# Cross-attention output projection moved to split high/low float32r matmuls for three of the four heads, with the buffers, semaphores and expert-weight loads that this needs

A Trainium2 kernel in raw Bass, reviewed for correctness before it was run.

## The reference

~~~python
import jax
import jax.numpy as jnp
from jax import lax
import numpy as np
D_MODEL = 2048
BATCH = 1
SEQ = 512
DEPTH = 1
CHUNK = 64
WINDOW = 128
WIN_CHUNKS = WINDOW // CHUNK
HEAD_DIM = 64
ATTN_WIDTH = D_MODEL // 2
N_Q_HEADS = ATTN_WIDTH // HEAD_DIM
N_KV_HEADS = 2
Q_PER_KV = N_Q_HEADS // N_KV_HEADS
KV_WIDTH = N_KV_HEADS * HEAD_DIM
POOL_WIDTH = D_MODEL - ATTN_WIDTH
POOL_WINDOWS = (2, 4, 8, 16)
N_POOL_GROUPS = len(POOL_WINDOWS)
POOL_GROUP = POOL_WIDTH // N_POOL_GROUPS
MIX_WIDTH = ATTN_WIDTH + POOL_WIDTH
MIX_IN = ATTN_WIDTH + 2 * KV_WIDTH + POOL_WIDTH
N_MEM = 256
X_HEADS = 4
X_HEAD_DIM = 128
X_WIDTH = X_HEADS * X_HEAD_DIM
N_GROUPS = 4
EXPERTS_PER_GROUP = 8
N_EXPERTS = N_GROUPS * EXPERTS_PER_GROUP
TOP_K = 2
D_FF_EXPERT = D_MODEL // 4
MOE_BLOCK = 128
EPS = 1e-6
NEG_INF = -1e30
kernel_name = "hybrid_swa_pool_memxattn_hmoe"
def rmsnorm(x, g):
    x32 = x.astype(jnp.float32)
    y = x32 * lax.rsqrt(jnp.mean(x32 * x32, axis=-1, keepdims=True) + EPS)
    return (y * g.astype(jnp.float32)).astype(x.dtype)
def alibi_slopes(n):
    return 2.0 ** (-8.0 * jnp.arange(1, n + 1, dtype=jnp.float32) / n)
def chunk_shift(t, n):
    if n == 0:
        return t
    pad = [(0, 0)] * t.ndim
    pad[1] = (n, 0)
    return jnp.pad(t, pad)[:, : t.shape[1]]
def sliding_window_attention(q, k, v, q_g, k_g, sinks):
    B, S, _ = q.shape
    nc = S // CHUNK
    q = rmsnorm(q.reshape(B, S, N_Q_HEADS, HEAD_DIM), q_g)
    k = rmsnorm(k.reshape(B, S, N_KV_HEADS, HEAD_DIM), k_g)
    v = v.reshape(B, S, N_KV_HEADS, HEAD_DIM)
    qc = q.reshape(B, nc, CHUNK, N_KV_HEADS, Q_PER_KV, HEAD_DIM)
    kc = k.reshape(B, nc, CHUNK, N_KV_HEADS, HEAD_DIM)
    vc = v.reshape(B, nc, CHUNK, N_KV_HEADS, HEAD_DIM)
    kb = jnp.concatenate([chunk_shift(kc, n) for n in range(WIN_CHUNKS - 1, -1, -1)], axis=2)
    vb = jnp.concatenate([chunk_shift(vc, n) for n in range(WIN_CHUNKS - 1, -1, -1)], axis=2)
    scores = jnp.einsum('bcqkgd,bcskd->bkgcqs', qc, kb,
                        preferred_element_type=jnp.float32) * (HEAD_DIM ** -0.5)
    i = jnp.arange(CHUNK)[:, None]
    slot = jnp.arange(WINDOW)[None, :]
    dist = jnp.abs(i + (WINDOW - CHUNK) - slot).astype(jnp.float32)
    slopes = alibi_slopes(N_Q_HEADS).reshape(N_KV_HEADS, Q_PER_KV)
    bias = -slopes[:, :, None, None] * dist
    src_chunk = jnp.arange(nc)[:, None] - (WIN_CHUNKS - 1) + slot // CHUNK
    valid = (src_chunk >= 0)[None, None, None, :, None, :]
    scores = jnp.where(valid, scores + bias[None, :, :, None], NEG_INF)
    sink = sinks.astype(jnp.float32).reshape(N_KV_HEADS, Q_PER_KV)[None, :, :, None, None, None]
    sink = jnp.broadcast_to(sink, scores.shape[:-1] + (1,))
    probs = jax.nn.softmax(jnp.concatenate([scores, sink], axis=-1), axis=-1)[..., :WINDOW]
    out = jnp.einsum('bkgcqs,bcskd->bcqkgd', probs.astype(vb.dtype), vb)
    return out.reshape(B, S, ATTN_WIDTH)
def multiscale_pool(u, pool_w, pool_scale):
    B, S, _ = u.shape
    ug = u.reshape(B, S, N_POOL_GROUPS, POOL_GROUP).astype(jnp.float32)
    cs = jnp.cumsum(ug, axis=1)
    count = jnp.arange(1, S + 1, dtype=jnp.float32)
    outs = []
    for gi, w in enumerate(POOL_WINDOWS):
        c = cs[:, :, gi]
        lag = jnp.pad(c[:, : S - w], ((0, 0), (w, 0), (0, 0)))
        mean = (c - lag) / jnp.minimum(count, float(w))[None, :, None]
        outs.append(mean - ug[:, :, gi])
    d = jnp.stack(outs, axis=2).astype(u.dtype)
    y = jnp.einsum('bsgc,gce->bsge', d, pool_w)
    return y.reshape(B, S, POOL_WIDTH) * pool_scale
def memory_cross_attention(h, mem_n, xq_w, xkv_w, xq_g, xk_g, xo_w):
    B, S, _ = h.shape
    M = mem_n.shape[1]
    q = rmsnorm((h @ xq_w).reshape(B, S, X_HEADS, X_HEAD_DIM), xq_g)
    k, v = jnp.split(mem_n @ xkv_w, 2, axis=-1)
    k = rmsnorm(k.reshape(B, M, X_HEADS, X_HEAD_DIM), xk_g)
    v = v.reshape(B, M, X_HEADS, X_HEAD_DIM)
    s = jnp.einsum('bqhd,bmhd->bhqm', q, k, preferred_element_type=jnp.float32) * (X_HEAD_DIM ** -0.5)
    p = jax.nn.softmax(s, axis=-1).astype(v.dtype)
    o = jnp.einsum('bhqm,bmhd->bqhd', p, v).reshape(B, S, X_WIDTH)
    return o @ xo_w
def hierarchical_moe(h, rg_w, rg_b, re_w, re_b, w_gate, w_up, w_down):
    B, S, D = h.shape
    T = B * S
    ht = h.reshape(T, D)
    g_logits = (ht @ rg_w).astype(jnp.float32) + rg_b.astype(jnp.float32)
    g_prob = jax.nn.softmax(g_logits, axis=-1)
    g_sel = jnp.argmax(g_logits, axis=-1)
    g_gate = jnp.take_along_axis(g_prob, g_sel[:, None], axis=-1)
    e_all = jnp.einsum('td,gde->tge', ht, re_w).astype(jnp.float32) + re_b.astype(jnp.float32)
    e_logits = jnp.take_along_axis(e_all, g_sel[:, None, None], axis=1)[:, 0]
    top_v, top_i = lax.top_k(e_logits, TOP_K)
    gate = g_gate * jax.nn.softmax(top_v, axis=-1)
    eid = g_sel[:, None] * EXPERTS_PER_GROUP + top_i
    A = T * TOP_K
    eid_f = eid.reshape(A).astype(jnp.int32)
    tok_f = jnp.repeat(jnp.arange(T, dtype=jnp.int32), TOP_K)
    gate_f = gate.reshape(A)
    order = jnp.argsort(eid_f)
    eid_s, tok_s, gate_s = eid_f[order], tok_f[order], gate_f[order]
    counts = jnp.bincount(eid_f, length=N_EXPERTS).astype(jnp.int32)
    start = jnp.cumsum(counts) - counts
    padded = (counts + MOE_BLOCK - 1) // MOE_BLOCK * MOE_BLOCK
    pad_end = jnp.cumsum(padded)
    pad_start = pad_end - padded
    dest = pad_start[eid_s] + (jnp.arange(A, dtype=jnp.int32) - start[eid_s])
    P = A + N_EXPERTS * MOE_BLOCK
    n_blocks = P // MOE_BLOCK
    slot_tok = jnp.zeros((P,), jnp.int32).at[dest].set(tok_s)
    slot_gate = jnp.zeros((P,), gate_s.dtype).at[dest].set(gate_s)
    blk_start = jnp.arange(n_blocks, dtype=jnp.int32) * MOE_BLOCK
    blk_expert = jnp.minimum(jnp.searchsorted(pad_end, blk_start, side='right'), N_EXPERTS - 1)
    xs = ht[slot_tok].reshape(n_blocks, MOE_BLOCK, D)
    def expert_block(args):
        xb, e = args
        return (jax.nn.silu(xb @ w_gate[e]) * (xb @ w_up[e])) @ w_down[e]
    ys = lax.map(expert_block, (xs, blk_expert)).reshape(P, D)
    ys = ys * slot_gate[:, None].astype(ys.dtype)
    out = jax.ops.segment_sum(ys, slot_tok, num_segments=T)
    return out.reshape(B, S, D)
def setup_inputs(seed: int = 0) -> dict:
    key = jax.random.key(seed)
    ks = jax.random.split(key, 25)
    f32 = jnp.float32
    nrm = lambda k, shape, scale: jax.random.normal(k, shape, f32) * scale
    gain = lambda k, shape: 1.0 + 0.02 * jax.random.normal(k, shape, f32)
    L = DEPTH
    return {
        "x": nrm(ks[0], (BATCH, SEQ, D_MODEL), 1.0),
        "mem": nrm(ks[1], (BATCH, N_MEM, D_MODEL), 1.0),
        "mix_norm_g": gain(ks[2], (L, D_MODEL)),
        "w_in": nrm(ks[3], (L, D_MODEL, MIX_IN), D_MODEL ** -0.5),
        "q_norm_g": gain(ks[4], (L, HEAD_DIM)),
        "k_norm_g": gain(ks[5], (L, HEAD_DIM)),
        "sink_logits": nrm(ks[6], (L, N_Q_HEADS), 0.5),
        "pool_w": nrm(ks[7], (L, N_POOL_GROUPS, POOL_GROUP, POOL_GROUP), POOL_GROUP ** -0.5),
        "pool_scale": gain(ks[8], (L, POOL_WIDTH)),
        "w_out": nrm(ks[9], (L, MIX_WIDTH, D_MODEL), MIX_WIDTH ** -0.5),
        "xattn_norm_g": gain(ks[10], (L, D_MODEL)),
        "mem_norm_g": gain(ks[11], (L, D_MODEL)),
        "xq_w": nrm(ks[12], (L, D_MODEL, X_WIDTH), D_MODEL ** -0.5),
        "xkv_w": nrm(ks[13], (L, D_MODEL, 2 * X_WIDTH), D_MODEL ** -0.5),
        "xq_norm_g": gain(ks[14], (L, X_HEAD_DIM)),
        "xk_norm_g": gain(ks[15], (L, X_HEAD_DIM)),
        "xo_w": nrm(ks[16], (L, X_WIDTH, D_MODEL), X_WIDTH ** -0.5),
        "ffn_norm_g": gain(ks[17], (L, D_MODEL)),
        "router_group_w": nrm(ks[18], (L, D_MODEL, N_GROUPS), D_MODEL ** -0.5),
        "router_group_b": nrm(ks[19], (L, N_GROUPS), 0.01),
        "router_expert_w": nrm(ks[20], (L, N_GROUPS, D_MODEL, EXPERTS_PER_GROUP), D_MODEL ** -0.5),
        "router_expert_b": nrm(ks[21], (L, N_GROUPS, EXPERTS_PER_GROUP), 0.01),
        "expert_w_gate": nrm(ks[22], (L, N_EXPERTS, D_MODEL, D_FF_EXPERT), D_MODEL ** -0.5),
        "expert_w_up": nrm(ks[23], (L, N_EXPERTS, D_MODEL, D_FF_EXPERT), D_MODEL ** -0.5),
        "expert_w_down": nrm(ks[24], (L, N_EXPERTS, D_FF_EXPERT, D_MODEL), D_FF_EXPERT ** -0.5),
    }
def reference(x, mem, mix_norm_g, w_in, q_norm_g, k_norm_g, sink_logits, pool_w, pool_scale,
              w_out, xattn_norm_g, mem_norm_g, xq_w, xkv_w, xq_norm_g, xk_norm_g, xo_w,
              ffn_norm_g, router_group_w, router_group_b, router_expert_w, router_expert_b,
              expert_w_gate, expert_w_up, expert_w_down):
    for l in range(DEPTH):
        h = rmsnorm(x, mix_norm_g[l])
        proj = h @ w_in[l]
        q, k, v, u = jnp.split(proj, [ATTN_WIDTH, ATTN_WIDTH + KV_WIDTH,
                                      ATTN_WIDTH + 2 * KV_WIDTH], axis=-1)
        a = sliding_window_attention(q, k, v, q_norm_g[l], k_norm_g[l], sink_logits[l])
        p = multiscale_pool(u, pool_w[l], pool_scale[l])
        x = x + jnp.concatenate([a, p], axis=-1) @ w_out[l]
        h = rmsnorm(x, xattn_norm_g[l])
        x = x + memory_cross_attention(h, rmsnorm(mem, mem_norm_g[l]), xq_w[l], xkv_w[l],
                                       xq_norm_g[l], xk_norm_g[l], xo_w[l])
        h = rmsnorm(x, ffn_norm_g[l])
        x = x + hierarchical_moe(h, router_group_w[l], router_group_b[l], router_expert_w[l],
                                 router_expert_b[l], expert_w_gate[l], expert_w_up[l],
                                 expert_w_down[l])
    return x
_drawn_inputs = setup_inputs
def setup_inputs(seed=0):
    import zlib
    import numpy as np
    out = dict(_drawn_inputs(seed))
    spreads = {}
    factors = {'mix_norm_g': 2.712,
     'q_norm_g': 6.319,
     'k_norm_g': 8.0,
     'sink_logits': 3.421,
     'xattn_norm_g': 8.0,
     'mem_norm_g': 5.878,
     'xq_norm_g': 5.533,
     'xk_norm_g': 8.0,
     'router_group_b': 32.384,
     'router_expert_b': 47.192,
     'ffn_norm_g': 8.0}
    for name, (base, spread) in spreads.items():
        noise = np.random.default_rng([zlib.crc32(name.encode()), seed]).standard_normal(out[name].shape)
        drawn = base * np.exp(spread * noise) if base else spread * noise
        out[name] = jnp.asarray(drawn.astype(out[name].dtype))
    for name, factor in factors.items():
        out[name] = (out[name] * factor).astype(out[name].dtype)
    return out
~~~

## The kernel before

This version passed the check below.

Parts that the change does not touch are left out, as marked.

~~~python
from contextlib import ExitStack
import concourse.bass as bass
from concourse import mybir
P = 128
F32 = mybir.dt.float32
I32 = mybir.dt.int32
F32R = mybir.dt.float32r
ALU = mybir.AluOpType
ACT = mybir.ActivationFunctionType
AX = mybir.AxisListType.X
ds = bass.ds
D = 2048
S = 512
NT = S // P
KD = D // P
HD = 64
NH = 16
CHUNK = 64
WIN = 3 * CHUNK
QKV = 1280
NCT = 18
NM = 256
XW = 512
XH = 4
XD = 128
POOLT = 8
NG, EPG = 4, 8
NE = NG * EPG
FF = 512
KF = FF // P
EPS = 1e-6
NEG = -1e30
SLOTS = 64
MORE = -(-S // SLOTS) - 1
NOVER = 2 * ((2 * S // (SLOTS + 1) + 1) // 2)
NBLK = NE + NOVER
TCOL = NBLK + 2
ABSENT = 1024
ROUND = 1.5 * 2.0 ** 29
CHK = 2048
TURN_BANKS = (2, 3, 6, 7)
POOL_BANKS = (4, 6, 7)
SCORE_BANKS = (0, 2, 1, 3)
LAST_BANKS = (6, 2, 0)
NSLOT = 12
EXTRA = 3
NA = 4
NCOL = NG + NE
def hybrid_block(nc, x, mem, mix_norm_g, w_in, q_norm_g, k_norm_g, sink_logits, pool_w, pool_scale,
                 w_out, xattn_norm_g, mem_norm_g, xq_w, xkv_w, xq_norm_g, xk_norm_g, xo_w, ffn_norm_g,
                 router_group_w, router_group_b, router_expert_w, router_expert_b,
                 expert_w_gate, expert_w_up, expert_w_down, out):
    hn_dram = nc.dram_tensor("normed_rows", (S, D), F32, kind="Internal").ap()
    with ExitStack() as ctx:
        def sb(name, shape, dt=F32):
            return ctx.enter_context(nc.sbuf_tensor(name, shape, dt))
        def sem(name):
            return ctx.enter_context(nc.semaphore(name))
        with ExitStack() as shared:
            shared.enter_context(nc.sbuf_tensor("slots_0_1", [P, 2 * CHK], F32))
            in_hi = shared.enter_context(nc.sbuf_tensor("w_in_high", [P, 2, KD // 2, P], F32R))
            in_lo = shared.enter_context(nc.sbuf_tensor("w_in_low", [P, 2, KD // 2, P], F32R))
            att_lo = shared.enter_context(nc.sbuf_tensor("attention_low", [P, KD // 2, S], F32R))
            w_hi = shared.enter_context(nc.sbuf_tensor("weight_high", [P, 4, 2, 512], F32R))
            w_lo = shared.enter_context(nc.sbuf_tensor("weight_low", [P, 4, 2, 512], F32R))
        ring = sb("weight_ring", [P, NSLOT * CHK])
        with nc.sbuf_tensor("normed_low", [P, NT, KD, P], F32R) as h_lo:
            pass
        X = sb("residual", [P, NT, D])
        with nc.sbuf_tensor("mix_high", [P, KD, S], F32R) as mix_hi:
            pass
        with ExitStack() as shared:
            shared.enter_context(nc.sbuf_tensor("below_last_y_low", [P, 6144], F32))
            last_lo = shared.enter_context(nc.sbuf_tensor("last_y_low", [P, 4, 512], F32R))
        H = sb("transposed_acts", [P, KD, S])
        with ExitStack() as shared:
            shared.enter_context(nc.sbuf_tensor("below_y", [P, D], F32))
            last_hi = shared.enter_context(nc.sbuf_tensor("last_y_high", [P, 4, 512], F32R))
            y_hi = shared.enter_context(nc.sbuf_tensor("y_high", [P, 4, 512], F32R))
            spread = shared.enter_context(nc.sbuf_tensor("spread", [P, S], F32R))
            shared.enter_context(nc.sbuf_tensor("ramp_of_tokens", [P, S], F32))
            last_spread = shared.enter_context(nc.sbuf_tensor("last_spread", [P, S], F32R))
        with nc.sbuf_tensor("pool_low", [P, KD // 2, S], F32R) as pool_lo:
            pass
        PB = sb("proj_buffer", [P, NCT * S])
        with ExitStack() as shared:
            tri_r = shared.enter_context(nc.sbuf_tensor("lower_triangle", [P, P], F32R))
            ones_r = shared.enter_context(nc.sbuf_tensor("ones_rounded", [P, P], F32R))
            M_r = shared.enter_context(nc.sbuf_tensor("picks_of_token", [P, NT + 1, NE], F32R))
            P_r = shared.enter_context(nc.sbuf_tensor("slot_of_pick", [P, 2 * NT, SLOTS], F32R))
            shared.enter_context(nc.sbuf_tensor("below_block_tokens", [P, 96], F32))
            Bv_r = shared.enter_context(nc.sbuf_tensor("block_tokens", [P, 2 * NT, TCOL], F32R))
        with nc.sbuf_tensor("y_low", [P, 4, 512], F32R) as y_lo:
# ... lines 94 to 99 left out
        NGR = 4 * KD + POOLT + 4
# ... lines 101 to 113 left out
        ps = ctx.enter_context(nc.psum_tensor("ps", [P, 8, 512], F32))
        def slot(s):
            return ring[:, s * CHK:(s + 1) * CHK]
        hs = PB[:, 0:2 * D].rearrange("p (b d) -> p b d", b=2)
        proj = PB[:, :].rearrange("p (c s) -> p c s", s=S)
        qx = PB[:, 4096:6144].rearrange("p (h s) -> p h s", s=S)
        SX = PB[:, 6144:8192].rearrange("p (b n) -> p b n", b=2)
# ... lines 121 to 126 left out
        L = vx[:, :, :].rearrange("p m n -> p (m n)")[:, 512:512 + NT * (NG + 1) * EPG].rearrange("p (t c) -> p t c", t=NT)
# ... lines 128 to 133 left out
        PTX = slot(7)[:, 0:1024]
        qn = slot(7)[:, 1024:1536].rearrange("p (h n) -> p h n", n=XD)
        junk = slot(7)[:, 1536:2048]
        xsT = Hf[:, 0:KD * P].rearrange("p (k n) -> p k n", n=P)
        extra = [[PB[:, 2048:4096]], [Hf[:, 4096:6144]], [Hf[:, 6144:8192]], [Hf[:, 3072:4096], PB[:, 7168:8192]]]
# ... lines 139 to 141 left out
        gu = Hf[:, 2560:2560 + FF]
        scr = ring[:, NA * CHK:NSLOT * CHK]
        memx = scr[:, 0:4096].rearrange("p (t d) -> p t d", t=2)
        memT = scr[:, 4096:8192].rearrange("p (k m) -> p k m", m=NM)
        sqm = scr[:, 8192:9216]
        rtm = scr[:, 9216:10240]
        bias = scr[:, 0:3072].rearrange("p (h n) -> p h n", n=WIN)
        Ssb = scr[:, 3072:4608].rearrange("p (h n) -> p h n", n=WIN)
        Spair = scr[:, 3072:4608].rearrange("p (j n) -> p j n", n=2 * WIN)
        PT = scr[:, 4608:6144].rearrange("p (j n) -> p j n", n=384)
        sq = scr[:, 6144:7168].rearrange("p (b n) -> p b n", b=2)
        rt = scr[:, 7168:8192].rearrange("p (b n) -> p b n", b=2)
        kdup = scr[:, 8192:9344].rearrange("p (g n) -> p g n", g=2)
        vA = scr[:, 9344:9856].rearrange("p (t c) -> p t c", t=NT)
        ramp = scr[:, 9856:9920].rearrange("p (g n) -> p g n", g=4)
        cnt16 = scr[:, 9920:9936]
        wsum = scr[:, 10240:11296].rearrange("p (b n) -> p b n", b=2)
        vTp = scr[:, 11296:11872]
        a_raw = scr[:, 12288:16384].rearrange("p (k s) -> p k s", s=S)
        dist = PB[:, 5120:5120 + WIN]
        mask = PB[:, 5376:5376 + WIN]
        G_MIX, G_XAT, G_MEM, G_FFN = 0, KD, 2 * KD, 3 * KD
        G_POOL = 4 * KD
        G_Q, G_K, G_XQ, G_XK = (G_POOL + POOLT + j for j in range(4))
        landed = [sem(f"landed{s}") for s in range(NSLOT)]
        used = sem("chunks_used")
        extra_in = sem("extra_in")
        first_up_in = sem("first_up_in")
        first_used = sem("first_halves_used")
        mem_in = [sem("mem_in0"), sem("mem_in1")]
        x_in = [sem(f"x_in{t}") for t in range(NT)]
        gain_in = sem("gain_in")
        small_in = sem("small_in")
        consts = sem("consts")
        eps_set = sem("eps_set")
        gain_turned = sem("gain_turned")
        gains = sem("gains")
# ... lines 179 to 234 left out
        xq_done = sem("xq_done")
        xq_sq = sem("xq_sq")
        xq_root = sem("xq_root")
        q_scaled = sem("q_scaled")
        q_turned = sem("q_turned")
        qx_ready = sem("qx_ready")
        xs_done = sem("xscores_done")
        xmax_done = sem("xmax_done")
        xexp_done = sem("xexp_done")
        xp_ready = sem("xprobs_ready")
        xp_turned = sem("xprobs_turned")
        xpt_dve = sem("xpt_dve")
        xpt_act = sem("xpt_act")
        xo_part = sem("xo_part")
        oT_ready = sem("oT_ready")
        logits_done = sem("logits_done")
        gmax_done = sem("gmax_done")
        gexp_done = sem("gexp_done")
        logits_ready = sem("logits_ready")
        logits_padded = sem("logits_padded")
        top_done = sem("top_done")
        texp_done = sem("texp_done")
        rounded_ready = sem("rounded_consts_ready")
        picks = sem("picks")
        ranks = sem("ranks")
        slot_onehot = sem("slot_onehot")
        block_onehot = sem("block_onehot")
        gates_onehot = sem("gates_onehot")
        tokens_done = sem("table_tokens_done")
        gates_done = sem("table_gates_done")
        first_ids = sem("first_ids")
# ... lines 266 to 293 left out
        OUT_ORDER = (2, 3, 0, 1)
# ... lines 295 to 297 left out
        SEQ_K = len(early)
        SEQ_Q = SEQ_K + 1
        SEQ_V = SEQ_Q + 8
        SEQ_U = SEQ_V + 1
        for n, ct in enumerate([8] + list(range(8)) + list(range(9, NCT))):
            early.append((n % 2, w_in_v[:, :, ct * P:(ct + 1) * P], P))
        HALVES_IN = 2 * NCT
        SEQ_POOL = len(early)
        early.append((0, pool_v, 256))
        SEQ_OUT = len(early)
# ... lines 308 to 310 left out
        SEQ_XQ = len(early)
        for c in range(4):
            early.append((c, xq_v[:, 4 * c:4 * c + 4, :], XW))
        SEQ_XO = len(early)
        for c in range(4):
            early.append((8 + c, xo_v[:, c:c + 1, :], D))
        UE = SEQ_XO - 1
# ... lines 318 to 321 left out
        def wait_past(eng, semaphore, value):
            if not isinstance(value, int) or value > 0:
                eng.wait_ge(semaphore, value)
        def chunk(n, width):
            return slot(early[n][0]).rearrange("p (k n) -> p k n", n=width)
        def chunk_landed(eng, n):
            eng.wait_ge(landed[early[n][0]], 16 * (loads_before[n] + 1))
        rq = {}
# ... lines 330 to 353 left out
        WINDOW = (((0, WIN, 0),), ((0, CHUNK, P), (CHUNK, P, 0)))
# ... lines 355 to 366 left out
        def unit(u):
            return ring[:, unit_slot(u) * CHK:(unit_slot(u) + 2) * CHK]
        grow = PB[0:NGR, 8192:8192 + P]
        @block.sync
        def _(sp):
# ... lines 372 to 379 left out
            for n, (s, src, width) in enumerate(early):
                if n in (2, 3):
                    for t in range(2 * n - 4, 2 * n - 2):
                        sp.dma_start(X[:, t, :], x[0, t * P:(t + 1) * P, :]).then_inc(x_in[t], 16)
                if n == SEQ_OUT + 1:
                    sp.wait_ge(halves_used, HALVES_IN)
                if n == SEQ_OUT + 3:
                    for t in range(NT):
                        sp.dma_start(X[:, t, :], x[0, t * P:(t + 1) * P, :]).then_inc(x_again, 16)
                if n == SEQ_XO:
                    sp.wait_ge(halves_used, HALVES_IN + 32)
                last = [m for m in range(n) if early[m][0] == s]
                if last:
                    sp.wait_ge(used, last[-1] + 1)
                sp.dma_start(slot(s).rearrange("p (k n) -> p k n", n=width), src).then_inc(landed[s], 16)
            for u in range(6):
                if u == 1:
                    sp.wait_ge(used, SEQ_XQ + 2)
                if u == 2:
                    sp.wait_ge(xq_done, NT)
                if u == 3:
                    sp.wait_ge(o_done, 28)
                    sp.wait_ge(parts_done, 32)
                sp.dma_start(unit(u), expert_unit(1 if u == 3 else 0, u)).then_inc(landed[unit_slot(u)], 16)
            def load_extra(j):
                at = j % 2 * CHK
                for buf in extra[j]:
                    n = buf.shape[1]
                    sp.dma_start(buf, expert_unit(EXTRA, j // 2)[:, at:at + n]).then_inc(extra_in, 16)
                    at += n
            sp.wait_ge(hn_stored[1], 32)
            sp.wait_ge(h_turned, 56)
            load_extra(0)
            sp.wait_ge(logits_done, 1)
            load_extra(1)
            load_extra(2)
# ... lines 416 to 456 left out
        def _(pool):
# ... lines 458 to 483 left out
            for i in range(4 * NT):
                t, b = i // 4, i % 4
                pool.wait_ge(h_hi_ready, i + 1)
                g.tensor_tensor(h_lo[:, t, 4 * b:4 * b + 4, :], whole[:, i % 2, :].rearrange("p (k n) -> p k n", n=P),
                                mix_hi[:, 4 * b:4 * b + 4, t * P:(t + 1) * P].bitcast(F32),
                                ALU.subtract).then_inc(h_lo_ready, 1)
            pool.wait_ge(kx_ready, 2)
            pool.wait_ge(used, 8)
# ... lines 492 to 494 left out
            g.iota(cnt16, pattern=[[1, 16]], base=1, channel_multiplier=0,
                   allow_small_or_imprecise_dtypes=True).then_inc(ramp_in, 1)
            link(g.iota(mask, pattern=[[-1, WIN]], base=CHUNK, channel_multiplier=1,
                        allow_small_or_imprecise_dtypes=True))
# ... lines 499 to 524 left out
            for i in range(8):
# ... lines 526 to 537 left out
                link(g.tensor_scalar(wsum[:, c, 16:528], wsum[:, c, 16:528], 1.0 / w, None, ALU.mult))
                g.tensor_tensor(u, wsum[:, c, 16:528], u, ALU.subtract).then_inc(d_ready, 1)
                pool.wait_ge(d_ready, i + 1)
            pool.wait_ge(used, SEQ_POOL + 1)
# ... lines 542 to 553 left out
            g.memset(hs[:, 0, :], 0.0).then_inc(xs_clear, 1)
            pool.wait_ge(xo_part, NT)
            g.memset(L[:, :, :], NEG).then_inc(logits_padded, 1)
            pool.wait_ge(xs_clear, 1)
            pool.wait_ge(hn_stored[1], 32)
            xs = hs[:, 0, :]
            def gather(pair):
# ... lines 561 to 565 left out
                else:
                    wait_past(pool, xs_turned, turned_)
                    g.tensor_copy(cols[:, 0:1], tokf[:, ds(column, 1)]).then_inc(idx_copied, 1)
                    pool.wait_ge(table_ready, 1)
                    pool.wait_ge(idx_copied, copied)
                g.indirect_dma_start(out=xs, out_offset=None, in_=hn_dram,
                                     in_offset=bass.IndirectOffsetOnAxis(ap=cols[:, 0:1], axis=0),
                                     bounds_check=S - 1, oob_is_err=False).then_inc(gathered, 16)
            gather(0)
            pool.wait_ge(table_ready, 1)
            g.iota(tramp, pattern=[[1, S]], base=0, channel_multiplier=0,
                   allow_small_or_imprecise_dtypes=True).then_inc(tramp_ready, 1)
            gather(1)
            with pool.Fori(2, NE // 2 + 1) as it:
# ... lines 580 to 587 left out
        def _(act):
# ... lines 589 to 623 left out
            def rows_high(t):
                for i in range(4 * t, 4 * t + 4):
                    b = i % 4
                    act.wait_ge(hT_ready, 8 + i + 1)
                    a.activation(mix_hi[:, 4 * b:4 * b + 4, t * P:(t + 1) * P],
                                 whole[:, i % 2, :].rearrange("p (k n) -> p k n", n=P), ACT.Copy).then_inc(h_hi_ready, 1)
            rows_high(0)
            rows_high(1)
# ... lines 632 to 640 left out
            def tile_high(v, half):
# ... lines 642 to 648 left out
                a.activation(in_hi[:, half], slot(s).rearrange("p (k n) -> p k n", n=P)[:, 8 * half:8 * half + 8, :],
                             ACT.Copy).then_inc(w_hi_ready, 1)
            def squares(n):
                act.wait_ge(halves_used, n * 2 + 2)
# ... lines 653 to 664 left out
            for m in range(2):
                a.activation(vx[:, m, :], ps[:, 6 + m, :], ACT.Copy).then_inc(vx_ready, 1)
            act.wait_ge(kx_ready, 2)
            tile_high(2, 0)
# ... lines 669 to 677 left out
            act.wait_ge(halves_used, 20)
            a.activation(vTp[:, CHUNK:CHUNK + S], ps[:, 5, :], ACT.Copy).then_inc(v_copied, 1)
            tile_high(21, 1)
            act.wait_ge(v_turned, 2)
            a.activation(vA[:, :, :], ps[:, 6, :].rearrange("p (t c) -> p t c", t=NT), ACT.Copy).then_inc(v_ready, 1)
            def exps(i):
                act.wait_ge(max_done, 2 * i + 2)
# ... lines 685 to 688 left out
            def u_copy(i):
                act.wait_ge(halves_used, 2 * i + 22)
                a.activation(proj[:, 10 + i, :], ps[:, 4 + i % 2 * 2, :], ACT.Copy).then_inc(u_ready, 1)
            def pt_copies(i):
                for j in (1, 3):
                    act.wait_ge(pt_turned, 4 * i + j + 1)
                    a.activation(PT[:, j, :], ps[:, j, 0:384], ACT.Copy).then_inc(pt_act, 1)
            exps(0)
            tile_high(22, 0)
# ... lines 698 to 718 left out
            def attention_high(i):
                t, g = i // 2, i % 2
                act.wait_ge(a_ready, i + 1)
                part = (slice(4 * g, 4 * g + 4), slice(t * P, (t + 1) * P))
                a.activation(mix_hi[:, part[0], part[1]], a_raw[:, part[0], part[1]], ACT.Copy).then_inc(att_hi_ready, 1)
            def weights_high(u):
                n = SEQ_OUT + u // 2
# ... lines 726 to 729 left out
                a.activation(w_hi[:, (u + 2) % 4], chunk(n, 512)[:, 2 * (u % 2):2 * (u % 2) + 2, :],
                             ACT.Copy).then_inc(w_hi_ready, 1)
            pool_high(0)
            pool_high(1)
# ... lines 734 to 743 left out
            pool_high(6)
            attention_high(2)
            pool_high(7)
            act.wait_ge(pv_done, 8)
            weights_high(2)
            weights_high(3)
            for i in range(3, 8):
                attention_high(i)
            for u in range(4, 8 * 4):
                weights_high(u)
                if u % 8 == 4 and u > 8:
                    squares_of(u // 8 - 1)
            for t in range(NT):
                square_of(3, t)
                root_of(6 + t)
            def query_squares(t):
                act.wait_ge(xq_done, t + 1)
                if t > 0:
                    act.wait_ge(parts_done, 16 + 4 * max(t - 2, 0))
                for h in range(XH):
                    a.activation(junk[:, h * XD:(h + 1) * XD], ps[:, 4 + t % 2, h * XD:(h + 1) * XD], ACT.Square,
                                 accum_out=qstat[:, 0, t, h:h + 1]).then_inc(xq_sq, 1)
                act.wait_ge(xq_sq, XH * t + XH)
                a.activation(qstat[:, 1, t, :], qstat[:, 0, t, :], ACT.Sqrt, bias=eps[:, 0:1],
                             scale=1.0 / XD).then_inc(xq_root, 1)
            def xexps(t):
                act.wait_ge(xmax_done, t + 1)
                for h in range(XH):
                    c = (t % 2) * 4 + h
                    a.activation(SX[:, t % 2, h * NM:(h + 1) * NM],
                                 ps[:, 6 + h // 2, (h % 2) * NM:(h % 2 + 1) * NM], ACT.Exp,
                                 bias=sm[:, 1, c:c + 1], scale=XD ** -0.5,
                                 accum_out=sm[:, 2, c:c + 1]).then_inc(xexp_done, 1)
            def probs_out(t):
                act.wait_ge(xp_turned, 2 * t + 1)
                a.activation(PTX[:, 0:512], ps[:, 6, :], ACT.Copy).then_inc(xpt_act, 1)
            def cross_squares(t):
                for n in range(4):
# ... lines 782 to 785 left out
            def scaled_rows(t):
                act.wait_ge(rstd_done, 10 + t + 1)
                if t < 2:
                    act.wait_ge(h_turned, 40)
                else:
                    act.wait_ge(h_turned, 4 * (t + 9))
                    act.wait_ge(hn_stored[t % 2], 16)
                for m in range(4):
                    k = 4 * ((m + 2) % 4)
                    a.activation(hs[:, t % 2, :].rearrange("q (k p) -> q k p", p=P)[:, k:k + 4, :],
                                 X[:, t, :].rearrange("q (p k) -> q k p", k=KD)[:, k:k + 4, :], ACT.Copy,
                                 scale=stat[:, 2, 10 + t:11 + t]).then_inc(rows_ready, 1)
            query_squares(0)
            query_squares(1)
            xexps(0)
            query_squares(2)
            probs_out(0)
            xexps(1)
            cross_squares(0)
            probs_out(1)
            xexps(2)
            root_of(10)
            scaled_rows(0)
            query_squares(3)
            probs_out(2)
            xexps(3)
            cross_squares(1)
            probs_out(3)
            root_of(11)
            scaled_rows(1)
            cross_squares(2)
            root_of(12)
            scaled_rows(2)
            act.wait_ge(tri_ready, 1)
            act.wait_ge(xs_done, NT)
            a.activation(tri_r[:, :], tri, ACT.Copy).then_inc(rounded_ready, 1)
            a.activation(ones_r[:, :], ones[:, :], ACT.Copy).then_inc(rounded_ready, 1)
            a.activation(M_r[:, NT, :], io[:, 0:NE], ACT.Copy, scale=0.0).then_inc(rounded_ready, 1)
            cross_squares(3)
            root_of(13)
            scaled_rows(3)
            a.activation(sm[:, 4, 0:1], eps[:, 0:1], ACT.Exp)
            act.wait_ge(gmax_done, 1)
            a.activation(rq["eg"], rq["gs"], ACT.Exp).then_inc(gexp_done, 1)
            act.wait_ge(top_done, 1)
            a.activation(rq["et"], rq["dt"], ACT.Exp).then_inc(texp_done, 1)
            def block_act(b, par, high=y_hi):
                act.wait_ge(used, b * 6 + (UE + 4))
                a.activation(gu.rearrange("q (f p) -> q f p", p=P), ps[:, 0, :].rearrange("q (p f) -> q f p", f=KF),
                             ACT.Copy).then_inc(gu_copied, 1)
                act.wait_ge(gu_turned, b + 1)
                wait_past(act, act_ready, b)
# ... lines 838 to 840 left out
                for side in range(2):
                    rows = slice(side * SLOTS, (side + 1) * SLOTS)
                    a.activation(high[par * SLOTS:(par + 1) * SLOTS, 2 * side:2 * side + 2, :], ps[rows, 4:6, :], ACT.Copy,
                                 scale=gate[rows, ds(b, 1)]).then_inc(y_act, 1)
# ... lines 845 to 861 left out
        def _(dve):
# ... lines 863 to 923 left out
            def cut_tile(v_, s, half):
                raw = slot(s).rearrange("p (k n) -> p k n", n=P)[:, 8 * half:8 * half + 8, :]
                dve.wait_ge(w_hi_ready, v_ + 1)
                if v_ >= 2:
                    dve.wait_ge(halves_used, v_ - 1)
                v.tensor_tensor(in_lo[:, half], raw, in_hi[:, half].bitcast(F32), ALU.subtract).then_inc(w_lo_ready, 1)
            for v_ in range(3):
                cut_tile(v_, v_ // 2 % 2, v_ % 2)
# ... lines 932 to 974 left out
            def softmax_top(i):
# ... lines 976 to 992 left out
                v.tensor_scalar(sm[:, 1, :], sm[:, 0, :], -1.0, None, ALU.mult).then_inc(max_done, 1)
                v.tensor_tensor(smv[:, 3], sinks, smv[:, 0], ALU.subtract).then_inc(max_done, 1)
            def softmax_divide(i):
                dve.wait_ge(exp_done, 9 * i + 9)
# ... lines 997 to 1028 left out
            def pool_low(m):
                dve.wait_ge(pool_hi_ready, m + 1)
                v.scalar_tensor_tensor(out=pool_lo[:, m, :], in0=ps[:, POOL_BANKS[m % 3], :],
                                       scalar=gT[:, G_POOL + m:G_POOL + m + 1], in1=mix_hi[:, 8 + m, :].bitcast(F32),
                                       op0=ALU.mult, op1=ALU.subtract).then_inc(pool_lo_ready, 1)
            def attention_low(i):
                t, g = i // 2, i % 2
                dve.wait_ge(att_hi_ready, i + 1)
                part = (slice(4 * g, 4 * g + 4), slice(t * P, (t + 1) * P))
                v.tensor_tensor(att_lo[:, part[0], part[1]], a_raw[:, part[0], part[1]],
                                mix_hi[:, part[0], part[1]].bitcast(F32), ALU.subtract).then_inc(att_lo_ready, 1)
            def cut_weights(u):
                raw = chunk(SEQ_OUT + u // 2, 512)[:, 2 * (u % 2):2 * (u % 2) + 2, :]
                dve.wait_ge(w_hi_ready, HALVES_IN + u + 1)
                if u >= 4:
                    dve.wait_ge(halves_used, HALVES_IN + u - 3)
                v.tensor_tensor(w_lo[:, (u + 2) % 4], raw, w_hi[:, (u + 2) % 4].bitcast(F32), ALU.subtract).then_inc(w_lo_ready, 1)
            def add_part(n, t):
                if t < 3:
# ... lines 1048 to 1077 left out
            def scale_rows(t):
                T = 6 + t
# ... lines 1080 to 1086 left out
            def query_scaled(t):
# ... lines 1088 to 1091 left out
                v.tensor_tensor(qn, ps[:, 4 + t % 2, :].rearrange("p (h n) -> p h n", n=XD),
                                wide(qstat[:, 2, t, :].unsqueeze(2), P, XH, XD), ALU.mult).then_inc(q_scaled, 1)
            def query_out(t):
                dve.wait_ge(q_turned, t + 1)
                v.tensor_scalar(qx[:, :, t * P:(t + 1) * P], ps[:, 2, :].rearrange("p (h n) -> p h n", n=P),
                                gT[:, G_XQ:G_XQ + 1], None, ALU.mult).then_inc(qx_ready, 1)
            def xmax(t):
                c = slice(4 * (t % 2), 4 * (t % 2) + 4)
                dve.wait_ge(xs_done, t + 1)
                link(v.tensor_reduce(sm[:, 0, c], ps[:, 6:8, :].rearrange("p b (h n) -> p (b h) n", n=NM), AX, ALU.max))
                v.tensor_scalar(sm[:, 1, c], sm[:, 0, c], -(XD ** -0.5), None, ALU.mult).then_inc(xmax_done, 1)
            def xnorm(t):
                c = slice(4 * (t % 2), 4 * (t % 2) + 4)
                dve.wait_ge(xexp_done, 4 * t + 4)
                link(v.reciprocal(sm[:, 5, c], sm[:, 2, c]))
                sx = SX[:, t % 2, :].rearrange("p (h n) -> p h n", n=NM)
                v.tensor_tensor(sx, sx, wide(sm[:, 5, c].unsqueeze(2), P, XH, NM), ALU.mult).then_inc(xp_ready, 1)
            def probs_out(t):
                dve.wait_ge(xp_turned, 2 * t + 2)
                v.tensor_copy(PTX[:, 512:1024], ps[:, 7, :]).then_inc(xpt_dve, 1)
            def values_out(t):
                dve.wait_ge(xo_part, t + 1)
                v.tensor_copy(H[:, 0:XH, t * P:(t + 1) * P],
                              ps[:, 3, :].rearrange("p (h n) -> p h n", n=P)).then_inc(oT_ready, 1)
            def add_cross(t):
                for n in range(4):
                    dve.wait_ge(o_done, 12 + 4 * t + n + 1)
                    xs_ = X[:, t, n * 512:(n + 1) * 512]
                    v.tensor_tensor(xs_, ps[:, n % 2, :], xs_, ALU.add).then_inc(x_added, 1)
            def row_scale(t):
                dve.wait_ge(root_done, 10 + t + 1)
                v.reciprocal(stat[:, 2, 10 + t:11 + t], stat[:, 1, 10 + t:11 + t]).then_inc(rstd_done, 1)
            def router_turned(t, part):
                for m in part:
                    b = (m + 2) % 4
                    dve.wait_ge(h_turned, (10 + t) * 4 + m + 1)
                    v.tensor_tensor(H[:, 4 * b:4 * b + 4, t * P:(t + 1) * P], ps[:, b, :].rearrange("p (k n) -> p k n", n=P),
                                    wide(gF[:, 4 * b:4 * b + 4].unsqueeze(2), P, 4, P), ALU.mult).then_inc(hT_ready, 1)
            add_part(3, 0)
            scale_rows(0)
            add_part(3, 1)
            scale_rows(1)
            add_part(3, 2)
            turned(6, H, 0, G_XAT)
            scale_rows(2)
            add_part(3, 3)
            turned(7, H, P, G_XAT)
            scale_rows(3)
            turned(8, H, 2 * P, G_XAT)
            turned(9, H, 3 * P, G_XAT)
            query_scaled(0)
            query_out(0)
            query_scaled(1)
            xmax(0)
            xnorm(0)
            probs_out(0)
            query_out(1)
            values_out(0)
            xmax(1)
            query_scaled(2)
            xnorm(1)
            add_cross(0)
            probs_out(1)
            query_out(2)
            values_out(1)
            xmax(2)
            xnorm(2)
# ... lines 1159 to 1215 left out
            v.tensor_tensor(r["gs"], L[:, :, NE:NCOL], wide(r["m1"][:, :, NG].unsqueeze(2), P, NT, NG),
                            ALU.subtract).then_inc(gmax_done, 1)
            for k in range(2):
                link(v.tensor_tensor(r["M"][:, k].rearrange("p t (g e) -> p t g e", e=EPG), of_groups("h1" if k == 0 else "h2"),
                                     gh_e, ALU.mult))
            dve.wait_ge(ranks, 1)
            R = ps[:, 5, 0:NT * NE].rearrange("p (t e) -> p t e", e=NE)
# ... lines 1223 to 1249 left out
            dve.wait_ge(tokens_done, 1)
            v.tensor_scalar(cols[0:SLOTS, :], ps[0:SLOTS, 4, 0:1], float(ABSENT), None, ALU.add).then_inc(first_ids, 1)
            v.tensor_scalar(cols[SLOTS:P, :], ps[0:SLOTS, 4, 1:2], float(ABSENT), None, ALU.add).then_inc(first_ids, 1)
            link(v.tensor_scalar(tokf[0:SLOTS, :], ps[0:SLOTS, 4, 0:TCOL], float(ABSENT), None, ALU.add))
            link(v.tensor_scalar(tokf[SLOTS:P, 0:TCOL - 1], ps[0:SLOTS, 4, 1:TCOL], float(ABSENT), None, ALU.add))
# ... lines 1255 to 1275 left out
            def add_part_of(i, bank, done, signal):
# ... lines 1277 to 1279 left out
                v.tensor_tensor(part, ps[:, bank:bank + 2, :].rearrange("p b n -> p (b n)"), part,
                                ALU.add).then_inc(signal, 1)
            def add_parts(added, half, last=False):
                for i in range(4 * half, 4 * half + 4):
                    add_part_of(i, (6, 2)[i % 2], added + (i + 1), sum_ready if last else part_added)
# ... lines 1285 to 1288 left out
            def y_rest(b, par, side, high, low):
                rows = slice(side * SLOTS, (side + 1) * SLOTS)
                dve.wait_ge(y_act, b * 2 + (side + 1))
                v.scalar_tensor_tensor(out=low[par * SLOTS:(par + 1) * SLOTS, 2 * side:2 * side + 2, :], in0=ps[rows, 4:6, :],
                                       scalar=gate[rows, ds(b, 1)],
                                       in1=high[par * SLOTS:(par + 1) * SLOTS, 2 * side:2 * side + 2, :].bitcast(F32),
                                       op0=ALU.mult, op1=ALU.subtract).then_inc(y_dve, 1)
            def block_dve(b, par, pair):
                if par == 0 and pair is not None:
# ... lines 1298 to 1337 left out
        def _(pe):
# ... lines 1339 to 1388 left out
            for b in range(2):
                mm(ps[:, b, :], ones[:, :], sqm[:, b * 512:(b + 1) * 512], start=True, stop=True).then_inc(xk_ss, 1)
            memory_values(1)
            pe.wait_ge(xk_root, 2)
# ... lines 1393 to 1412 left out
            def head_sums(n, bank, b):
                pe.wait_ge(q_sq, n + 1)
                mm(ps[:, bank, :], blk[:, :], sq[:, b, :], start=True, stop=True).then_inc(q_ss, 1)
            pe.wait_ge(vx_ready, 2)
            col_tile(0, 7)
# ... lines 1418 to 1522 left out
            def turn_scaled(t):
                T = 6 + t
# ... lines 1525 to 1580 left out
            def xscores(t):
# ... lines 1582 to 1587 left out
                for h in range(XH):
                    ins = mm(ps[:, 6 + h // 2, (h % 2) * NM:(h % 2 + 1) * NM], qx[:, h, t * P:(t + 1) * P],
                             kx[:, h, :], start=True, stop=True, skip_group_check=True)
                ins.then_inc(xs_done, 1)
            def xturn(t):
# ... lines 1593 to 1598 left out
            def xvalues(t):
                pe.wait_ge(xpt_act, t + 1)
                pe.wait_ge(xpt_dve, t + 1)
                if t > 0:
                    pe.wait_ge(oT_ready, t)
                if t == NT - 1:
                    pe.wait_ge(hT_ready, 42)
                for h in range(XH):
                    for m in range(2):
                        ins = mm(ps[:, 3, h * P:(h + 1) * P], vx[:, m, h * P:(h + 1) * P],
                                 PTX[:, (2 * h + m) * P:(2 * h + m + 1) * P], start=(m == 0), stop=(m == 1),
                                 skip_group_check=True)
                ins.then_inc(xo_part, 1)
            def cross_out(t):
                pe.wait_ge(oT_ready, t + 1)
                for n in range(4):
                    if 4 * t + n >= 2:
                        pe.wait_ge(x_added, 16 + 4 * t + n - 1)
                    for c in range(4):
                        if t == 0 and n == 0:
                            chunk_landed(pe, SEQ_XO + c)
                        ins = mm(ps[:, n % 2, :], H[:, c, t * P:(t + 1) * P], chunk(SEQ_XO + c, D)[:, 0, n * 512:(n + 1) * 512],
                                 start=(c == 0), stop=(c == 3))
                    ins.then_inc(o_done, 1)
            def turn_router(t, summed, part):
                pe.wait_ge(qx_ready, XH)
                pe.wait_ge(oT_ready, min(summed + 1, NT))
                for m in part:
                    b = (m + 2) % 4
                    pe.wait_ge(rows_ready, 4 * t + m + 1)
                    if m == 2:
                        pe.wait_ge(x_added, 16 + 4 * summed)
                    pe.wait_ge(hT_ready, (10 + t) * 4 + (m - 3))
                    for k in range(4 * b, 4 * b + 4):
                        ins = turn(ps[:, b, (k % 4) * P:(k % 4 + 1) * P], hs[:, t % 2, k * P:(k + 1) * P], ident[:, :])
                    ins.then_inc(h_turned, 1)
            def logits(t, part):
                if t == 0:
                    pe.wait_ge(router_in, 16 * (NG + 1))
                    pe.wait_ge(q_scaled, NT)
                for m in part:
                    b = (m + 2) % 4
                    pe.wait_ge(hT_ready, (10 + t) * 4 + m + 1)
                    for k in range(4 * b, 4 * b + 4):
                        ins = mm(ps[:, 4, t * NCOL:(t + 1) * NCOL], H[:, k, t * P:(t + 1) * P], wr[:, k, :],
                                 start=(m == 0 and k == 4 * b), stop=(m == 3 and k == 4 * b + 3), skip_group_check=True)
                return ins
            queries(0)
# ... lines 1647 to 1731 left out
            def gate_up_weights(b, u, kk):
# ... lines 1733 to 1739 left out
                return unit(u).rearrange("p (k n) -> p k n", n=FF)[:, kk, :]
            def spread_matmuls(i, bank, onehot, high, low, start=True, stop=True):
                t, side = part_of(i)
                for y in (high, low):
# ... lines 1744 to 1746 left out
                return ins
            def spread_parts(before, half, last=False):
                for i in range(4 * half, 4 * half + 4):
                    if i >= 2:
# ... lines 1751 to 1858 left out
_INS = ['x', 'mem', 'mix_norm_g', 'w_in', 'q_norm_g', 'k_norm_g', 'sink_logits', 'pool_w', 'pool_scale', 'w_out',
# ... lines 1860 to 1862 left out
_OUTS = [((1, S, D), 'float32')]
def kernel(**inputs):
# ... lines 1865 to 1870 left out
    for name in _INS:
        a = _np.ascontiguousarray(inputs[name])
        arrays[f"in_{name}_dram"] = a
        args.append(nc.dram_tensor(f"in_{name}_dram", a.shape, _mybir.dt.from_np(a.dtype), kind="ExternalInput").ap())
    for i, (shape, dtype) in enumerate(_OUTS):
        dt = _mybir.dt.from_np(_np.dtype(dtype))
        args.append(nc.dram_tensor(f"out_{i}_dram", shape, dt, kind="ExternalOutput").ap())
# ... lines 1878 to 1882 left out
~~~

## The change

The projection by `xo_w` ran as plain fp32 matmuls over four heads. For the first `CUT = 3` heads the change splits activations and weights into a rounded float32r part and a float32r remainder, then sums high·high, high·low and low·high in the same PSUM group; the fourth head stays fp32. ScalarE makes the high parts and VectorE the remainders, in ring slots and columns of the activation buffer that are free at that time. Expert unit 0 is now loaded after the projection, because its slots hold the high weights.

~~~diff
--- before.py
+++ after.py
@@ -62,8 +62,9 @@
             in_lo = shared.enter_context(nc.sbuf_tensor("w_in_low", [P, 2, KD // 2, P], F32R))
             att_lo = shared.enter_context(nc.sbuf_tensor("attention_low", [P, KD // 2, S], F32R))
             w_hi = shared.enter_context(nc.sbuf_tensor("weight_high", [P, 4, 2, 512], F32R))
             w_lo = shared.enter_context(nc.sbuf_tensor("weight_low", [P, 4, 2, 512], F32R))
+            slot_10 = shared.enter_context(nc.sbuf_tensor("cross_out_low", [P, CHK], F32R))
         ring = sb("weight_ring", [P, NSLOT * CHK])
         with nc.sbuf_tensor("normed_low", [P, NT, KD, P], F32R) as h_lo:
             pass
         X = sb("residual", [P, NT, D])
@@ -159,8 +160,12 @@
         vTp = scr[:, 11296:11872]
         a_raw = scr[:, 12288:16384].rearrange("p (k s) -> p k s", s=S)
         dist = PB[:, 5120:5120 + WIN]
         mask = PB[:, 5376:5376 + WIN]
+        CUT = 3
+        xo_hi = [att_lo[:, :, :].rearrange("p k s -> p (k s)")[:, 0:CHK], att_lo[:, :, :].rearrange("p k s -> p (k s)")[:, CHK:2 * CHK],
+                 w_hi[:, :, :, :].rearrange("p r k n -> p (r k n)")[:, 0:CHK]]
+        xo_lo = [w_lo[:, :, :, :].rearrange("p r k n -> p (r k n)")[:, c * CHK:(c + 1) * CHK] for c in range(2)] + [slot_10[:, :]]
         G_MIX, G_XAT, G_MEM, G_FFN = 0, KD, 2 * KD, 3 * KD
         G_POOL = 4 * KD
         G_Q, G_K, G_XQ, G_XK = (G_POOL + POOLT + j for j in range(4))
         landed = [sem(f"landed{s}") for s in range(NSLOT)]
@@ -246,8 +251,11 @@
         xpt_dve = sem("xpt_dve")
         xpt_act = sem("xpt_act")
         xo_part = sem("xo_part")
         oT_ready = sem("oT_ready")
+        o_hi_ready = sem("o_high_ready")
+        xo_hi_ready = sem("xo_high_ready")
+        xo_lo_ready = sem("xo_low_ready")
         logits_done = sem("logits_done")
         gmax_done = sem("gmax_done")
         gexp_done = sem("gexp_done")
         logits_ready = sem("logits_ready")
@@ -391,14 +399,14 @@
                 last = [m for m in range(n) if early[m][0] == s]
                 if last:
                     sp.wait_ge(used, last[-1] + 1)
                 sp.dma_start(slot(s).rearrange("p (k n) -> p k n", n=width), src).then_inc(landed[s], 16)
-            for u in range(6):
+            for u in (1, 2, 0, 3, 4, 5):
                 if u == 1:
                     sp.wait_ge(used, SEQ_XQ + 2)
                 if u == 2:
                     sp.wait_ge(xq_done, NT)
-                if u == 3:
+                if u == 0:
                     sp.wait_ge(o_done, 28)
                     sp.wait_ge(parts_done, 32)
                 sp.dma_start(unit(u), expert_unit(1 if u == 3 else 0, u)).then_inc(landed[unit_slot(u)], 16)
             def load_extra(j):
@@ -755,8 +763,17 @@
                     squares_of(u // 8 - 1)
             for t in range(NT):
                 square_of(3, t)
                 root_of(6 + t)
+            def xo_high(c):
+                chunk_landed(act, SEQ_XO + c)
+                a.activation(xo_hi[c], slot(8 + c), ACT.Copy).then_inc(xo_hi_ready, 1)
+            def values_high(t):
+                act.wait_ge(xo_part, t + 1)
+                a.activation(mix_hi[:, 0:CUT, t * P:(t + 1) * P], ps[:, 3, 0:CUT * P].rearrange("p (h n) -> p h n", n=P),
+                             ACT.Copy).then_inc(o_hi_ready, 1)
+            for c in range(CUT):
+                xo_high(c)
             def query_squares(t):
                 act.wait_ge(xq_done, t + 1)
                 if t > 0:
                     act.wait_ge(parts_done, 16 + 4 * max(t - 2, 0))
@@ -799,19 +816,23 @@
             query_squares(1)
             xexps(0)
             query_squares(2)
             probs_out(0)
+            values_high(0)
             xexps(1)
             cross_squares(0)
             probs_out(1)
+            values_high(1)
             xexps(2)
             root_of(10)
             scaled_rows(0)
             query_squares(3)
             probs_out(2)
+            values_high(2)
             xexps(3)
             cross_squares(1)
             probs_out(3)
+            values_high(3)
             root_of(11)
             scaled_rows(1)
             cross_squares(2)
             root_of(12)
@@ -1110,10 +1131,15 @@
                 dve.wait_ge(xp_turned, 2 * t + 2)
                 v.tensor_copy(PTX[:, 512:1024], ps[:, 7, :]).then_inc(xpt_dve, 1)
             def values_out(t):
                 dve.wait_ge(xo_part, t + 1)
-                v.tensor_copy(H[:, 0:XH, t * P:(t + 1) * P],
-                              ps[:, 3, :].rearrange("p (h n) -> p h n", n=P)).then_inc(oT_ready, 1)
+                v.tensor_copy(H[:, CUT:XH, t * P:(t + 1) * P], ps[:, 3, CUT * P:XH * P].rearrange("p (h n) -> p h n", n=P))
+                dve.wait_ge(o_hi_ready, t + 1)
+                v.tensor_tensor(mix_hi[:, XH:XH + CUT, t * P:(t + 1) * P], ps[:, 3, 0:CUT * P].rearrange("p (h n) -> p h n", n=P),
+                                mix_hi[:, 0:CUT, t * P:(t + 1) * P].bitcast(F32), ALU.subtract).then_inc(oT_ready, 1)
+            def xo_low(c):
+                dve.wait_ge(xo_hi_ready, c + 1)
+                v.tensor_tensor(xo_lo[c], slot(8 + c), xo_hi[c].bitcast(F32), ALU.subtract).then_inc(xo_lo_ready, 1)
             def add_cross(t):
                 for n in range(4):
                     dve.wait_ge(o_done, 12 + 4 * t + n + 1)
                     xs_ = X[:, t, n * 512:(n + 1) * 512]
@@ -1139,8 +1165,10 @@
             scale_rows(3)
             turned(8, H, 2 * P, G_XAT)
             turned(9, H, 3 * P, G_XAT)
             query_scaled(0)
+            for c in range(CUT):
+                xo_low(c)
             query_out(0)
             query_scaled(1)
             xmax(0)
             xnorm(0)
@@ -1613,13 +1641,18 @@
                 pe.wait_ge(oT_ready, t + 1)
                 for n in range(4):
                     if 4 * t + n >= 2:
                         pe.wait_ge(x_added, 16 + 4 * t + n - 1)
-                    for c in range(4):
+                    part, cols = slice(t * P, (t + 1) * P), slice(n * 512, (n + 1) * 512)
+                    for c in range(CUT):
                         if t == 0 and n == 0:
-                            chunk_landed(pe, SEQ_XO + c)
-                        ins = mm(ps[:, n % 2, :], H[:, c, t * P:(t + 1) * P], chunk(SEQ_XO + c, D)[:, 0, n * 512:(n + 1) * 512],
-                                 start=(c == 0), stop=(c == 3))
+                            pe.wait_ge(xo_lo_ready, c + 1)
+                        mm(ps[:, n % 2, :], mix_hi[:, c, part], xo_hi[c][:, cols], start=(c == 0), stop=False)
+                        mm(ps[:, n % 2, :], mix_hi[:, c, part], xo_lo[c][:, cols], start=False, stop=False)
+                        mm(ps[:, n % 2, :], mix_hi[:, XH + c, part], xo_hi[c][:, cols], start=False, stop=False)
+                    if t == 0 and n == 0:
+                        chunk_landed(pe, SEQ_XO + CUT)
+                    ins = mm(ps[:, n % 2, :], H[:, CUT, part], slot(8 + CUT)[:, cols], start=False, stop=True)
                     ins.then_inc(o_done, 1)
             def turn_router(t, summed, part):
                 pe.wait_ge(qx_ready, XH)
                 pe.wait_ge(oT_ready, min(summed + 1, NT))
~~~

## The check

The check is the build for the chip, then a run in the instruction-level simulator with its race detector on. The run must end, and the outputs must be finite and agree with the reference within bounds. The ways it can end:

A. it passes
B. a data race: two accesses to the same memory (SBUF, PSUM or DRAM) that nothing orders, a PSUM bank conflict among them
C. a semaphore race: a wait that different increments can meet, or an increment or clear that is not ordered with a wait and can change what the wait sees
D. deadlock or hang: instructions wait on each other for ever, whether the build finds the cycle, the simulator stops, or the run times out
E. NaN or inf turns up in an output or on the way
F. wrong values: finite, but they differ from the reference by more than the check allows
G. a read of memory that was never written or still holds another tile's data, or an access out of bounds
H. the build refuses the kernel: no space, an operand or instruction that the hardware rules do not allow, or a check of the builder such as low-precision accumulation
I. the chip stops the program with an error

## The review, before the run

**Bank 3, two readers (least trusted).** `xvalues(t)` writes all four heads into `ps[:, 3, :]` and signals `xo_part`. Before, only VectorE read these values.

Now `values_high(t)` on ScalarE does `act.wait_ge(xo_part, t + 1)` and reads `ps[:, 3, 0:CUT * P]`. `values_out(t)` on VectorE does `dve.wait_ge(xo_part, t + 1)` and at once runs `v.tensor_copy(H[:, CUT:XH, ...], ps[:, 3, CUT * P:XH * P]...)`. Its `dve.wait_ge(o_hi_ready, t + 1)` stands after that copy, so it protects only the subtraction.

Both engines are released by the same increment. They read columns 0–383 and 384–511 of one 2 KiB bank on all 128 partitions, and in these two functions no semaphore lies between the two reads. Disjoint columns do not help: the Trainium skill's PSUM page states that two engines on one bank and quadrant collide, two reads included.

At t = 0 ScalarE has just finished `probs_out(0)` and VectorE has finished `probs_out(0)` and perhaps `query_out(1)`. Both are then likely to be parked on `xo_part`, so overlap is likely.

The rest of the visible kernel avoids this pattern:
- `probs_out` gives bank 6 to ScalarE and bank 7 to VectorE.
- `pool_low` waits for `pool_hi_ready`.
- `y_rest` waits for `y_act`, and the two sides use different quadrants.

Moving the `o_hi_ready` wait above the copy would close this.

**The same copy carries no increment.** PE reads `H[:, CUT, part]` after `oT_ready`, which only the following subtraction raises. VectorE's FIFO should make this safe, but every other visible VectorE result read by another engine has its own increment. This is a second, weaker exposure to the detector.

**Ring slots.** The shared stack adds up to 4096+2048+2048+4096+4096+4096 = 20480 floats, so `slot_10` is exactly slot 10. `xo_hi` is slots 4, 5 and 6. `xo_lo` is slots 8, 9 and 10, each remainder written in place over its raw chunk. Slot 7 (`PTX`, `qn`, `junk`) is untouched.

Old readers of slots 4–6 finish before `halves_used >= HALVES_IN + 32`. SP waits for that before loading `SEQ_XO`, and ScalarE waits for those chunks. Safe.

**Weight chain.** `landed` → ScalarE `xo_hi_ready` → VectorE `xo_lo_ready` → PE, with three increments against waits of 1 to 3. Slot 11 still has `chunk_landed(pe, SEQ_XO + CUT)`. Safe.

**Expert loads.** Judging by the old waits, units 1 and 2 are slots 0–3 and unit 0 is slots 4–5. Unit 0 now waits for `o_done >= 28` (12 + 16, all of `cross_out`), and units 3 to 5 follow it. Each `landed` semaphore gets the same count as before. Safe.

**Activation aliasing.** `mix_hi` lies on `H`. The writes to rows 0–2, 3 and 4–6 of token tile t come after `xo_part`, hence after `queries(t)`. `router_turned(t)` overwrites them only after `add_cross(t)` has seen `o_done`. Safe.

**Reuse of bank 3 by PE.** `oT_ready` follows both VectorE reads and, through `o_hi_ready`, ScalarE's read. Safe.

**Deadlock.** For t = 0 and 1 ScalarE's next `xexps` already depended on `values_out(t)`, so the added wait closes no cycle. For t = 3, `xvalues` waits for `hT_ready` 42, which needs `scaled_rows(0)`, earlier on ScalarE. The VectorE and PE order there is partly hidden. A `row_scale(1)` ahead of `router_turned(0, ...)` would hang, but nothing shown suggests that order.

**Numerics and dtypes.** Three products drop only low·low, as a high/low split should. The float32r operands are written as float32r. The fp32 matmul closes the group with `start=False`. `start` and `stop` each occur once per group.

Chances: A 21%, B 65%, C 1%, D 5%, E 1%, F 3%, G 1%, H 2%, I 1%.

Forecast: B.

## The result

The version failed with a data race.

~~~text
PsumBankConflict: PSUM bank conflict (core 0): Activation READ(ps) and the earlier DVE READ(ps) both use PSUM bank 3, partitions 0-31, and nothing orders them: the earlier instruction is DVE instruction #332 and engine Activation is only synchronized with DVE instructions through #330. Two engines may not access one 2048-byte PSUM bank within the same 32-partition quadrant at the same time, reads included and whether or not their bytes overlap (here partitions 0-127 on DVE and 0-127 on Activation): the bank is one single-ported RAM per partition and the hardware does not arbitrate. On trn2 the NEFF runs to completion and NRT reports TRAINIUM_NC_ERROR_TYPE_PSUM_COLLISION (NRT_EXEC_COMPLETED_WITH_ERR, code 1004), a colliding read can return corrupted data and a colliding Activation or DVE write is mostly dropped; measured for every pairing of a PE write, an Activation read or write and a DVE read or write in one block, clean across quadrants and across banks. Order the two with a semaphore wait, or put them on different banks. (neuron-cc's scheduler fences such pairs, in a pass concourse does not run; Tile serializes the accesses to each PSUM bank.)
Prior Instruction I-2385 : DVE TensorCopy wait:S[xo_part]>=1 out=[dt.float32@transposed_acts_set+1536:[[8192, 128], [1, 128]]] in=[dt.float32@ps_set+1920:[[4096, 128], [1, 128]]] 
Current Instruction I-1337 : ACT Activation wait:S[xo_part]>=1 out=[dt.float32r@mix_high_set:[[8192, 128], [512, 3], [1, 128]]] in=[dt.float32@ps_set+1536:[[4096, 128], [1, 384]], 0, 1, 0] func=ActivationFunctionType.Copy  update:S[o_high_ready]++1
~~~

## The repair

A later version passed the same check. Against the failing version:

~~~diff
--- before.py
+++ after.py
@@ -1126,20 +1126,20 @@
                 dve.wait_ge(xexp_done, 4 * t + 4)
                 link(v.reciprocal(sm[:, 5, c], sm[:, 2, c]))
                 sx = SX[:, t % 2, :].rearrange("p (h n) -> p h n", n=NM)
                 v.tensor_tensor(sx, sx, wide(sm[:, 5, c].unsqueeze(2), P, XH, NM), ALU.mult).then_inc(xp_ready, 1)
             def probs_out(t):
                 dve.wait_ge(xp_turned, 2 * t + 2)
                 v.tensor_copy(PTX[:, 512:1024], ps[:, 7, :]).then_inc(xpt_dve, 1)
             def values_out(t):
                 dve.wait_ge(xo_part, t + 1)
+                dve.wait_ge(o_hi_ready, t + 1)
                 v.tensor_copy(H[:, CUT:XH, t * P:(t + 1) * P], ps[:, 3, CUT * P:XH * P].rearrange("p (h n) -> p h n", n=P))
-                dve.wait_ge(o_hi_ready, t + 1)
                 v.tensor_tensor(mix_hi[:, XH:XH + CUT, t * P:(t + 1) * P], ps[:, 3, 0:CUT * P].rearrange("p (h n) -> p h n", n=P),
                                 mix_hi[:, 0:CUT, t * P:(t + 1) * P].bitcast(F32), ALU.subtract).then_inc(oT_ready, 1)
             def xo_low(c):
                 dve.wait_ge(xo_hi_ready, c + 1)
                 v.tensor_tensor(xo_lo[c], slot(8 + c), xo_hi[c].bitcast(F32), ALU.subtract).then_inc(xo_lo_ready, 1)
             def add_cross(t):
                 for n in range(4):
                     dve.wait_ge(o_done, 12 + 4 * t + n + 1)
                     xs_ = X[:, t, n * 512:(n + 1) * 512]
~~~

## Why

**The fault.** The change gives the values that cross-attention leaves in PSUM bank 3 a second reader. `xvalues(t)` on PE fills `ps[:, 3, ...]` and signals `xo_part`. ScalarE's `values_high(t)` waits with `act.wait_ge(xo_part, t + 1)` and reads `ps[:, 3, 0:CUT * P]`.

VectorE's `values_out(t)` waits with `dve.wait_ge(xo_part, t + 1)` and then copies `ps[:, 3, CUT * P:XH * P]` into `H`. The line `dve.wait_ge(o_hi_ready, t + 1)` comes after that copy, so it orders only the subtraction behind ScalarE's read. The copy and the ScalarE read are both released by one PE increment.

**The message.** Both instructions show `wait:S[xo_part]>=1`, which is t = 0.
- Bank 3 starts at element 3 × 512 = 1536.
- The ScalarE read starts at 1536 and takes 384 elements, which are heads 0 to 2.
- The VectorE read starts at 1536 + 384 = 1920 and takes 128 elements, which is head 3.
- Its output at 1536 in `transposed_acts_set` is `H[:, 3, 0:128]`, since one row of `H` is `S` = 512 elements.

The bytes are disjoint, but the bank is the same and both reads span partitions 0-127. The tool applies its rule by bank and 32-partition quadrant, reads included.

The tool says ScalarE is synchronized with VectorE only through #330, and the copy is #332. In code order, the VectorE instruction before the copy is the `tensor_scalar` of `query_out(1)`. Before that comes the `tensor_copy` of `probs_out(0)`.

If each counts as one number, `probs_out(0)` is #330. That fits, because PE waits for `xpt_dve` before it raises `xo_part`, so ScalarE learns of VectorE's progress only up to there. The numbering is inferred from the code order.

**The repair.** One line moves: `dve.wait_ge(o_hi_ready, t + 1)` now stands above the copy. ScalarE raises `o_high_ready` on completion of its own read (`update:S[o_high_ready]++1`), so both VectorE reads of bank 3 start after that read has ended. This is a real ordering on every trip and does not merely silence the check.

The other direction was already closed. PE waits for `oT_ready` before it refills bank 3. The subtraction raises it, and the copy stands before the subtraction in VectorE's queue. So `values_high(t + 1)` cannot meet the copy of trip t.

The retained `dve.wait_ge(xo_part, t + 1)` does not remove the fault. It is implied once `o_hi_ready` has reached t + 1, since ScalarE itself waited for `xo_part`.

The expert-unit order, the `slot_10` placement, the weight splitting and the matmul group are unchanged in the passing version, so none of them caused this failure. The copy still carries no increment of its own, and the check accepts that.

**Not settled.** The failing run stops at its first conflict, so it does not show trips 1 to 3. For trip 1 the lines shown leave the two reads just as unordered (not run); the VectorE order around trips 2 and 3 is partly left out. The cost of making the copy wait for ScalarE is not shown.

## On a chip

Yes, whenever the two reads overlap in time: the Trainium skill's PSUM page reports that a ScalarE read and a VectorE read of one bank and quadrant raise a collision error, even at disjoint columns, and that colliding reads mostly return wrong data. The tool message says that a colliding read can return corrupted data, with the program running to completion and reporting code 1004. Nothing shown ran this kernel on a chip, so how often the reads would overlap there is unknown.

## The review in hindsight

The review named the fault, the two instructions and the trip, and forecast the right letter. The deciding step was to set the two waits side by side, "Both engines are released by the same increment", and then to note that `dve.wait_ge(o_hi_ready, t + 1)` "stands after that copy, so it protects only the subtraction". It did not let the disjoint columns excuse the overlap. Its proposed cure, moving that wait above the copy, is the line the repair moved.

Its second worry was that the copy carries no increment and so is "a second, weaker exposure to the detector". The passing version keeps the copy that way, so the detector accepts it. The review had half closed this itself through VectorE's queue order.

The deadlock it left open, over a `row_scale(1)` placed too early, did not occur in the passing version. That part of the code is among the lines left out, so it could not have been closed by reading.

## What to carry to other kernels

When a change gives a PSUM bank a second reading engine, check every pair of accesses by bank and 32-partition quadrant; the Trainium skill's PSUM page counts two engines' reads that overlap in time as a collision even at disjoint columns. Two engines that wait on the same producer's semaphore are each ordered after the producer, but those waits do not order them against each other. Check also that a wait stands before the first access it must protect, since a wait one instruction too late leaves that access unordered.
